# A change to a kernel

A Trainium2 kernel in raw Bass. Each change is traced through the code before it is run; then its result is given, and at the end why.

## The inputs

From the reference program:

~~~python
D_MODEL = 1024
BATCH = 1
SEQ = 1024
DEPTH = 1
CHUNK = 64
HEAD_DIM = 64
A_HEADS = 8
A_KV_HEADS = 2
A_GROUP = A_HEADS // A_KV_HEADS
A_WINDOW = 128
A_WIN_CHUNKS = A_WINDOW // CHUNK
REL_BUCKETS = 32
REL_MAX_DIST = 128
B_HEADS = 4
B_KEY_DIM = 64
B_VAL_DIM = 64
C_HEADS = 4
C_HEAD_DIM = 64
C_GROUPS = 2
C_STATE = 64
C_CONV = 4
D_HEADS = 4
D_QBLOCK = 128
N_BRANCH = 4
A_Q_W = A_HEADS * HEAD_DIM
A_KV_W = A_KV_HEADS * HEAD_DIM
B_K_W = B_HEADS * B_KEY_DIM
B_V_W = B_HEADS * B_VAL_DIM
C_INNER = C_HEADS * C_HEAD_DIM
C_BC_W = C_GROUPS * C_STATE
C_CONV_DIM = C_INNER + 2 * C_BC_W
D_W = D_HEADS * HEAD_DIM
IN_SPLITS = (A_Q_W, A_KV_W, A_KV_W, B_K_W, B_K_W, B_V_W, B_V_W, C_INNER, C_CONV_DIM, C_HEADS, D_W, D_W, D_W, D_HEADS, N_BRANCH * D_MODEL)
D_IN = sum(IN_SPLITS)
N_EXPERTS = 64
N_EXPERT_GROUPS = 8
TOPK_GROUPS = 4
TOP_K = 6
EXPERT_FF = 256
SHARED_FF = 256
ROUTED_SCALE = 2.5
MOE_BLOCK = 128
MOE_BLOCKS_PER_STEP = 8
DEEPNORM_ALPHA = (2.0 * DEPTH) ** 0.25
~~~

The reference program's inputs, by name, type and shape:

~~~text
x: float32 [1, 1024, 1024]
ln_in_g: float32 [1024]
ln_in_b: float32 [1024]
w_in: float32 [1, 1024, 7432]
a_sinks: float32 [1, 8]
rel_bias: float32 [32, 8]
b_lower_bounds: float32 [1, 256]
b_norm_w: float32 [1, 256]
c_conv_w: float32 [1, 4, 512]
c_conv_b: float32 [1, 512]
c_dt_bias: float32 [1, 4]
c_a_log: float32 [1, 4]
c_d_skip: float32 [1, 4]
c_norm_w: float32 [1, 256]
d_f_bias: float32 [1, 4]
w_br_a: float32 [1, 512, 1024]
w_br_b: float32 [1, 256, 1024]
w_br_c: float32 [1, 256, 1024]
w_br_d: float32 [1, 256, 1024]
w_out: float32 [1, 1024, 1024]
ln1_g: float32 [1, 1024]
ln1_b: float32 [1, 1024]
w_router: float32 [1, 1024, 64]
router_bias: float32 [1, 64]
w_exp_gate: float32 [1, 64, 1024, 256]
w_exp_up: float32 [1, 64, 1024, 256]
w_exp_down: float32 [1, 64, 256, 1024]
w_sh_gate: float32 [1, 1024, 256]
w_sh_up: float32 [1, 1024, 256]
w_sh_down: float32 [1, 256, 1024]
ln2_g: float32 [1, 1024]
ln2_b: float32 [1, 1024]
~~~

## The kernel

This version passes the check below. Parts that the changes do not touch are left out, as marked.

~~~python
from contextlib import ExitStack
import numpy as np
import concourse.bass as bass
from concourse import mybir
F32 = mybir.dt.float32
BF16 = mybir.dt.bfloat16
U32 = mybir.dt.uint32
I32 = mybir.dt.int32
ALU = mybir.AluOpType
ACT = mybir.ActivationFunctionType
AX = mybir.AxisListType
P = 128
D = 1024
T = 1024
KT = D // P
NT = T // P
HALF = 512
HD = 64
A_HEADS, A_PAIRS = 8, 4
WIN = 192
SUB = 16
NSUB = P // SUB
NE, TOPK, GROUPS, TOPG = 64, 6, 8, 4
FF = 256
OVER = 47
AHEAD = 1
NB = NE + AHEAD
ALPHA = 2.0 ** 0.25
# ... lines 29 to 35 stand in the diff
CDT, DQ, DK, DV, DF, GATE = 2560, 2564, 2820, 3076, 3332, 3336
HT0 = 0
YT0 = HT0 + KT * T
W0 = YT0 + 10 * T
SLOT = KT * 256
R1 = W0 + 2 * SLOT
R2 = R1 + 8192
R3 = R2 + 8192
WK = R3 + 6400
ARENA = WK + 5400
class Shared:
    pass
class Slot:
    def __init__(self, pieces, units):
        self.pieces, self.units = pieces, units
def bcast(ap, shape):
    return ap.to_broadcast(shape)
def setup(nc, ctx, ins):
    g = Shared()
    g.nc, g.ctx, g.ins = nc, ctx, ins
    def sb(name, shape, dt=F32):
        return ctx.enter_context(nc.sbuf_tensor(name, shape, dt))
    stage_sems = []
    def keep(name):
        return nc.alloc_semaphore(name=name)
    def sem(name):
        stage_sems.append(keep(name))
        return stage_sems[-1]
    def release():
        nc.clear_and_free_semaphores(stage_sems)
        stage_sems.clear()
        nc.all_engine_barrier()
    g.sb, g.sem, g.keep, g.release = sb, sem, keep, release
    g.arena = sb("arena", [P, ARENA])
    def region(at, *dims):
        n = int(np.prod(dims))
        assert at + n <= ARENA
        names = "abcd"[:len(dims)]
        ap = g.arena[:, at:at + n]
        if len(dims) == 1:
            return ap
        kw = {c: d for c, d in zip(names, dims)}
        return ap.rearrange(f"p ({' '.join(names)}) -> p {' '.join(names)}", **kw)
    g.region = region
    g.bank = ctx.enter_context(nc.psum_tensor("banks", [P, 8, HALF], F32))
    g.hT = region(HT0, KT, T)
    g.yT = region(YT0, 10, T)
    g.wslot = [region(W0 + i * SLOT, KT, 256) for i in range(2)]
    g.qA = region(R1, A_PAIRS, T)
    g.kA = region(R1 + 4096, 2, HD + T)
    g.vA = region(R1 + 4096 + 2 * (HD + T), NT, P)
    g.qB = region(R2, 2, T)
    g.fB = region(R2 + 2048, 2, T)
    g.igB = region(R2 + 4096, NT, 512)
    g.cX = region(R3, 4, T + 3)
    g.zC = region(R3 + 4 * (T + 3), NT, 256)
    g.qD = region(R1, 2, T)
    g.kD = region(R1 + 2048, 2, T)
    g.vD = region(R1 + 2048 + 4096, NT, 256)
    g.ident = sb("ident", [P, P])
    g.ident16 = sb("ident16", [P, P], BF16)
    g.neg_below = sb("neg_below", [P, P], BF16)
    g.neg_above = sb("neg_above", [P, P], BF16)
    g.g_in, g.b_in = sb("g_in", [P, KT]), sb("b_in", [P, KT])
    g.rows = sb("rows", [8, T])
    g.tok_rows = sb("tok_rows", [P, NT, 8])
    g.sinks = sb("sinks", [P, A_HEADS])
    g.dskip = sb("dskip", [P, 4])
    g.rowbias, g.rowlog = sb("rowbias", [8, 1]), sb("rowlog", [8, 1])
    g.lbB = sb("lbB", [P, 2])
    g.normB, g.normC = sb("normB", [P, 2]), sb("normC", [P, 2])
    g.convw, g.convb = sb("convw", [P, 4, 4]), sb("convb", [P, 4])
    g.relb, g.onehot = sb("relb", [32, A_HEADS]), region(YT0 + 9 * T, 256)[0:32]
    g.index, g.list, g.flag = sb("index", [P, 4, 4], U32), sb("list", [P, 4, 2]), sb("flag", [P, 1])
    g.row_to, g.pad_row = sb("row_to", [P, 4], U32), sb("pad_row", [P, 1])
    g.row, g.weight = sb("row", [P, 4, 1]), sb("weight", [P, 4])
    g.relwide = region(WK + 3584, A_HEADS, P)[0:32]
    g.const_ready, g.params = keep("const_ready"), keep("params")
    g.proj_ready, g.proj_read = keep("proj_ready"), keep("proj_read")
    g.w_loaded = [keep("w_loaded0"), keep("w_loaded1")]
    return g
def plan_slots(g):
# ... lines 118 to 127 left out
    def plain(dst):
        return lambda act, h, bank: [(dst[:, h * HALF:(h + 1) * HALF], bank)]
    def halves(dst, off):
        return lambda act, h, bank: [
            (dst[0:HD, 0, off + h * HALF:off + (h + 1) * HALF], bank[0:HD]),
            (dst[HD:P, 1, off + h * HALF:off + (h + 1) * HALF], bank[HD:P])]
# ... lines 134 to 157 left out
    g.slots_b = len(S)
# ... lines 159 to 162 left out
    gate_slots(g, 0, GATES_B)
    g.slots_c = len(S)
    gate_slots(g, GATES_B, GATES_B + GATES_C)
    g.slots_d = len(S)
    gate_slots(g, GATES_B + GATES_C, SPILLED, whole_units=False)
# ... lines 168 to 170 left out
    g.first_unit = [sum(len(s.units) for s in S[:n]) for n in range(len(S) + 1)]
    g.gate_unit = [u for u, (n, unit) in enumerate(g.U) if unit[4] is None]
    g.gate_number = {u: v for v, u in enumerate(g.gate_unit)}
    g.gates = g.nc.dram_tensor("gates", [4 * SPILLED, P, HALF], F32, kind="Internal").ap()
    g.spilled = g.keep("spilled")
# ... lines 176 to 182 left out
def load_slot(g, sp, n):
    if n >= 2:
        sp.wait_ge(g.proj_ready, g.first_unit[n - 1])
    for at, src in g.S[n].pieces:
        sp.dma_start(g.wslot[n % 2][:, :, at:at + src.shape[2]], src).then_inc(g.w_loaded[n % 2], 16)
# ... lines 188 to 194 left out
def project_part(g, pe, u, q, banks):
    n, (kind, col, width, at, _) = g.U[u]
    if u == g.first_unit[n] and q == 0:
# ... lines 198 to 201 left out
    if kind == "fm":
        mm = pe.matmul(bank[0:width], w[:, q, col:col + width], g.hT[:, q, at * HALF:(at + 1) * HALF],
# ... lines 204 to 213 left out
def read_unit(g, act, u, banks):
    n, (kind, col, width, at, place) = g.U[u]
    act.wait_ge(g.proj_ready, u + 1)
    bank = proj_bank(g, u, banks)
    for dst, src in place(act, at, bank if kind == "tm" else bank[0:width]):
        ins = act.activation(dst, src, ACT.Copy)
    ins.then_inc(g.proj_read, 1)
def filler(g, pe, first_slot, last_slot):
    parts = [(u, q) for u in range(g.first_unit[first_slot], g.first_unit[last_slot]) for q in range(KT)]
    def fill(n=None):
        n = len(parts) if n is None else n
        for u, q in parts[:n]:
            project_part(g, pe, u, q, (6, 7))
        del parts[:n]
    return fill
def stage_gate(g, act, u, staging):
    v = g.gate_number[u]
    act.wait_ge(g.proj_ready, u + 1)
    if v:
        act.wait_ge(g.spilled, 16 * v)
    act.activation(staging, proj_bank(g, u, (6, 7)), ACT.Copy).then_inc(g.proj_read, 1)
def stager(g, act, first_slot, last_slot, staging):
    units = list(range(g.first_unit[first_slot], g.first_unit[last_slot]))
    done = [0]
    def stage(n=None):
        n = len(units) if n is None else min(n, len(units))
        for u in units[done[0]:n]:
            if u in g.gate_number:
                stage_gate(g, act, u, staging)
            else:
                read_unit(g, act, u, (6, 7))
        done[0] = max(done[0], n)
    return stage
def spill_gates(g, sp, first_slot, last_slot, staging):
    for n in range(first_slot, last_slot):
        for u in range(g.first_unit[n], g.first_unit[n + 1]):
            if u in g.gate_number:
                sp.wait_ge(g.proj_read, u + 1)
                v = g.gate_number[u]
                sp.dma_start(g.gates[v], staging).then_inc(g.spilled, 16)
        load_slot(g, sp, n + 2)
    sp.wait_ge(g.spilled, 16 * (v + 1))
def norm_in_and_project(g):
# ... lines 257 to 275 left out
    n_units = g.first_unit[g.slots_a]
# ... lines 277 to 288 left out
    tok = [[g.hT[:, k, h * HALF:(h + 1) * HALF] for h in range(2)] for k in half]
    t1, t2 = g.region(R2 + 4096, 4, HALF), g.region(R2 + 6144, 4, HALF)
    t3, t4 = g.region(R3 + 2056, 4, HALF), g.region(R3 + 4 * (T + 3), 4, HALF)
    t3_late = g.region(YT0, 4, HALF)
# ... lines 293 to 304 left out
    def kept(n, r):
        a, b = g.block_out[n]
        place = {0: (a, 0), 1: (a, 0), 2: (a, 1), 5: (a, 1), 4: (b, 1), 3: (b, 0), 6: (b, 0)}[r]
        return place[0][:, place[1] * HALF:(place[1] + 1) * HALF]
# ... lines 309 to 318 left out
    with nc.Block() as block:
        @block.sync
        def _(sp):
            for m in range(4):
                sp.dma_start(x[:, m, :], xt[m]).then_inc(x_in[m], 16)
            load_slot(g, sp, 0)
            load_slot(g, sp, 1)
# ... lines 326 to 341 left out
            load_slot(g, sp, 2)
# ... lines 343 to 351 left out
            for n in range(3, g.slots_a + 2):
                if 0 <= n - 2 - g.blocks_from < N:
                    sp.wait_ge(prod, 7 * (n - 1 - g.blocks_from))
                load_slot(g, sp, n)
            sp.wait_ge(bias_in, 48)
        @block.gpsimd
        def _(pool):
# ... lines 359 to 363 left out
            pool.affine_select(out=g.ident[:], in_=g.ident[:], compare_op=ALU.not_equal, fill=1.0, base=0,
                               pattern=[[-1, P]], channel_multiplier=1).then_inc(g.const_ready, 1)
            pool.affine_select(out=g.ident16[:], in_=g.ident16[:], compare_op=ALU.not_equal, fill=1.0, base=0,
                               pattern=[[-1, P]], channel_multiplier=1).then_inc(g.const_ready, 1)
            pool.affine_select(out=g.neg_below[:], in_=g.neg_below[:], compare_op=ALU.is_ge, fill=NEG, base=0,
                               pattern=[[1, P]], channel_multiplier=-1).then_inc(g.const_ready, 1)
            pool.affine_select(out=g.neg_above[:], in_=g.neg_above[:], compare_op=ALU.is_ge, fill=NEG, base=0,
# ... lines 371 to 439 left out
        def _(act):
# ... lines 441 to 446 left out
            def turned(h):
                for k in range(0, KT, 2):
                    i = h * KT + k
                    act.wait_ge(xT_ready, i + 1)
                    act.activation(g.hT[:, k, h * HALF:(h + 1) * HALF], turn_bank(h, k), ACT.Identity,
# ... lines 452 to 457 left out
            for u in range(3):
                read_unit(g, act, u, banks)
            turned(1)
            read_unit(g, act, 3, banks)
# ... lines 462 to 468 left out
            for u in range(4, g.rows_unit):
                read_unit(g, act, u, banks)
# ... lines 471 to 484 left out
            for u in range(g.rows_unit, n_units):
                read_unit(g, act, u, banks)
        @block.vector
        def _(dve):
            def statistics(i):
                now = tile_group(i)
                for m in range(now.start, now.stop):
                    dve.wait_ge(x_in[m], 16)
                    for a in range(2):
                        dve.bn_stats(stats[:, m, a, :], x[:, m, a * HALF:(a + 1) * HALF]).then_inc(stat_done, 1)
# ... lines 495 to 507 left out
            def turned(h):
                for k in range(1, KT, 2):
                    i = h * KT + k
                    dve.wait_ge(xT_ready, i + 1)
                    dve.tensor_scalar(g.hT[:, k, h * HALF:(h + 1) * HALF], turn_bank(h, k),
# ... lines 513 to 693 left out
def mix_a(g):
# ... lines 695 to 712 left out
    def sync(sp):
        for n in range(g.slots_a, g.slots_b):
            load_slot(g, sp, n + 2)
    def tensor(pe):
# ... lines 717 to 749 left out
        fill = filler(g, pe, g.slots_a, g.slots_b)
        pe.wait_ge(masked, 4)
        for i in range(N + 5):
            if i < N:
                score(i)
            fill(1)
            if 2 <= i < N + 2:
                turn(i - 2)
            fill(1)
# ... lines 759 to 762 left out
        fill()
# ... lines 764 to 774 left out
                    in1=g.biasA[:, 4 * h + j, lo(m):], scale=0.125, scalar=g.sinks[:, 4 * h + j:4 * h + j + 1],
                    op0=ALU.add, op1=ALU.max, accum_out=maxA[:, m, h, j:j + 1]).then_inc(rowmax, 1)
            dve.wait_ge(rowmax, 2 * (u + 1))
            dve.tensor_scalar(negA[:, m, :, j], maxA[:, m, :, j], -1.0, None, ALU.mult).then_inc(negmax, 1)
        def turned(u):
            dve.wait_ge(pT_ready, u + 1)
            if u >= 2:
                dve.wait_ge(pv_done, u - 1)
            dve.tensor_copy(probsT[u % 2].rearrange("p a b n -> p (a b n)"),
                            bank[:, 2 + u % 2, :]).then_inc(pT_read, 1)
        def norm(m):
            dve.wait_ge(sink_exp, m + 1)
            dve.tensor_tensor(sumA[:, m], sumA[:, m], sinkA[:, m], ALU.add).then_inc(den_done, 1)
            dve.wait_ge(den_done, m + 1)
            dve.reciprocal(sumA[:, m], sumA[:, m]).then_inc(rden, 1)
            dve.wait_ge(rden, m + 1)
            dve.wait_ge(pv_done, 4 * (m + 1))
            if m:
                dve.wait_ge(yT_ready, m)
            dve.tensor_tensor(y.rearrange("p (h n) -> p h n", h=A_HEADS),
                              bank[:, 4 + m % 2, :].rearrange("p (h n) -> p h n", h=A_HEADS),
                              bcast(sumA[:, m].rearrange("p a b -> p (a b)").unsqueeze(2), [P, A_HEADS, HD]),
                              ALU.mult).then_inc(y_done, 1)
        for i in range(N + 4):
            if i < N:
                row_max(i)
                if i % 4 == 3:
                    m = i // 4
                    dve.wait_ge(negmax, i + 1)
                    dve.tensor_tensor(sinkA[:, m].rearrange("p a b -> p (a b)"), g.sinks[:],
                                      negA[:, m].rearrange("p a b -> p (a b)"), ALU.add).then_inc(sink_gap, 1)
            if 2 <= i < N + 2:
                turned(i - 2)
            if i >= 7 and (i - 7) % 4 == 0:
                norm((i - 7) // 4)
    def scalar(act):
        stage = stager(g, act, g.slots_a, g.slots_b, None)
        for u in range(N + 1):
            if u < N:
                m, j = divmod(u, 4)
                act.wait_ge(negmax, u + 1)
                for h in range(2):
                    p = probs[u % 2][:, h, HD + lo(m):]
                    act.activation(p, p, ACT.Exp, bias=negA[:, m, h, j:j + 1],
                                   accum_out=sumA[:, m, h, j:j + 1]).then_inc(probs_done, 1)
                if j == 3:
                    act.wait_ge(sink_gap, m + 1)
                    act.activation(sinkA[:, m], sinkA[:, m], ACT.Exp).then_inc(sink_exp, 1)
            stage(2 * u // KT)
            if u >= 9 and (u - 9) % 4 == 0:
                m = (u - 9) // 4
                read_yT(act, m)
        for m in range(NT - 2, NT):
            read_yT(act, m)
        stage()
    return mixer(sync, None, tensor, vector, scalar)
def mix_b(g):
    nc, sem, bank = g.nc, g.sem, g.bank
    N = 2 * NT
    key = g.region(YT0 + 6144, 2, T)
    gapsb = [g.region(YT0 + 8192 + 1024 * i, NSUB, P) for i in range(2)]
    o_all = g.region(WK, NT, 256)
    at = WK + 2048
    qz = [g.region(at + 1024 + 256 * i, 2, P) for i in range(2)]
    att = [g.region(at + 1536 + 256 * i, 2, P) for i in range(2)]
    expb = g.region(at + 2048, P)
    qdec = g.region(at + 2176, P)
    kdec = g.region(at + 2304, P)
    kdecT = g.region(at + 2432, P)
    state = g.region(at + 2560, 2, 2, HD)
    qgap = g.region(at + 2816, NSUB, SUB)
    sq = g.region(YT0 + 8192, NT, 256)
    ss = g.sb("ssB", [P, NT, 4])
    (cleared, gap, gap_min, gap_exp, kf, qg, qg_min,
     qg_exp, qz_done, expb_done, qdec_done, klast, kdec_done, att_ready, att_read, att_cut, kT_ready, kT_read, o_ready,
     o_read, u_ready, st_done, gt, tail, sse, ssq, n1, yT_ready, yT_read) = [
        sem("b_" + n) for n in (
            "cleared gap gap_min gap_exp kf qg qg_min "
            "qg_exp qz expb qdec klast kdec att_ready att_read att_cut kT_ready kT_read o_ready "
            "o_read u_ready state gt tail sse ssq n1 yT_ready yT_read").split()]
# ... lines 855 to 862 stand in the diff
    def mids(j, m):
        return g.fB[:, j, m * P + SUB // 2 - 1:(m + 1) * P:SUB]
    def cut(pool, u):
        pool.wait_ge(att_read, u + 1)
# ... lines 867 to 873 stand in the diff
            b = tile(g.fB[:, j, :], m)
            if u >= 2:
                pool.wait_ge(att_ready, u - 1)
            pool.tensor_tensor(gapsb[u % 2], bcast(mids(j, m).unsqueeze(2), [P, NSUB, P]),
                               bcast(b.unsqueeze(1), [P, NSUB, P]), ALU.subtract).then_inc(gap, 1)
        for u in range(2):
            subtract(u)
        pool.wait_ge(g.a_yT_read, NT)
        for i in range(2):
            pool.memset(qz[i], 0.0).then_inc(cleared, 1)
        pool.memset(state, 0.0).then_inc(cleared, 1)
        pool.wait_ge(cleared, 3)
        for u in range(N):
            if u >= 2:
                subtract(u)
            if u >= 1:
                cut(pool, u - 1)
        cut(pool, N - 1)
# ... lines 892 to 901 stand in the diff
            act.activation(gapsb[u % 2], gapsb[u % 2], ACT.Exp).then_inc(gap_exp, 1)
            act.wait_ge(qg_min, u + 1)
            act.activation(qgap, qgap, ACT.Exp).then_inc(qg_exp, 1)
        exps(0)
        read_beside()
        for u in range(N):
            m, j = divmod(u, 2)
            b, k = tile(g.fB[:, j, :], m), u % 2
            if u:
                act.wait_ge(st_done, 2 * u)
            act.activation(expb, b, ACT.Exp).then_inc(expb_done, 1)
            if u:
                act.wait_ge(kT_ready, u)
            act.activation(kdec, b, ACT.Exp, bias=b[:, P - 1:P], scale=-1.0).then_inc(klast, 1)
            act.wait_ge(att_ready, u + 1)
            if u >= 2:
                act.wait_ge(o_ready, u - 1)
            act.activation(att[k], bank[:, k, 0:256].rearrange("p (h n) -> p h n", h=2),
                           ACT.Copy).then_inc(att_read, 1)
            act.wait_ge(kT_ready, u + 1)
            if u:
                act.wait_ge(u_ready, u)
# ... lines 924 to 930 stand in the diff
        act.wait_ge(kdec_done, N)
        act.wait_ge(g.proj_read, g.first_unit[g.slots_b])
        act.activation(gt_buf, g_in, ACT.Tanh, scale=0.5).then_inc(gt, 1)
        read_beside()
        act.wait_ge(sse, 1)
        act.activation(ss[:], ss[:], ACT.Sqrt).then_inc(ssq, 1)
        read_beside()
        for m in range(NT):
            act.wait_ge(yT_ready, m + 1)
            for j in range(2):
                ins = act.activation(tile(g.yT[:, 4 + j, :], m), bank[:, m % 2, j * P:(j + 1) * P], ACT.Copy,
                                     scale=g.normB[:, j:j + 1])
            ins.then_inc(yT_read, 1)
        read_beside(len(beside))
    def vector(dve):
        dve.wait_ge(cleared, 3)
        def factors(u):
            m, j = divmod(u, 2)
            k = u % 2
            b, q, kk = tile(g.fB[:, j, :], m), tile(g.qB[:, j, :], m), tile(key[:, j, :], m)
            if u:
                dve.wait_ge(qz_done, 2 * u)
            dve.tensor_tensor(qgap, b.rearrange("p (i s) -> p i s", i=NSUB),
                              bcast(mids(j, m).unsqueeze(2), [P, NSUB, SUB]), ALU.subtract).then_inc(qg, 1)
            dve.wait_ge(gap, u + 1)
            dve.tensor_scalar(gapsb[k], gapsb[k], CLAMP, None, ALU.min).then_inc(gap_min, 1)
            dve.wait_ge(qg, u + 1)
            dve.tensor_scalar(qgap, qgap, CLAMP, None, ALU.min).then_inc(qg_min, 1)
            dve.wait_ge(gap_exp, u + 1)
            dve.tensor_tensor(gapsb[k], gapsb[k], bcast(kk.unsqueeze(1), [P, NSUB, P]), ALU.mult).then_inc(kf, 1)
            dve.wait_ge(qg_exp, u + 1)
            if u >= 2:
                dve.wait_ge(att_ready, u - 1)
            qf = qgap.rearrange("p i s -> p (i s)")
            dve.tensor_tensor(qz[k][0:HD, 0, :], qf[0:HD], q[0:HD], ALU.mult).then_inc(qz_done, 1)
            dve.tensor_tensor(qz[k][HD:P, 1, :], qf[HD:P], q[HD:P], ALU.mult).then_inc(qz_done, 1)
        factors(0)
        for u in range(N):
            m, j = divmod(u, 2)
            q, kk = tile(g.qB[:, j, :], m), tile(key[:, j, :], m)
            dve.wait_ge(expb_done, u + 1)
            if u:
                dve.wait_ge(o_ready, u)
            dve.tensor_tensor(qdec, expb, q, ALU.mult).then_inc(qdec_done, 1)
            dve.wait_ge(klast, u + 1)
            dve.tensor_tensor(kdec, kdec, kk, ALU.mult).then_inc(kdec_done, 1)
            if u + 1 < N:
                factors(u + 1)
            dve.wait_ge(u_ready, u + 1)
            dve.wait_ge(o_ready, u + 1)
            dve.wait_ge(qdec_done, u + 1)
            for h in range(2):
                r = slice(h * HD, (h + 1) * HD)
                dve.scalar_tensor_tensor(out=state[r, j, h, :], in0=state[r, j, h, :], scalar=expb[r, P - 1:P],
                                         in1=bank[r, 5, h * HD:(h + 1) * HD],
                                         op0=ALU.mult, op1=ALU.add).then_inc(st_done, 1)
        dve.wait_ge(o_read, NT)
        dve.wait_ge(kf, N)
        dve.tensor_tensor(sq, o_all, o_all, ALU.mult).then_inc(tail, 1)
        dve.wait_ge(tail, 1)
        dve.tensor_reduce(ss[:].rearrange("p m h -> p (m h)"),
                          sq.rearrange("p m (h n) -> p (m h) n", h=4), AX.X, ALU.add).then_inc(tail, 1)
        dve.wait_ge(tail, 2)
        dve.tensor_scalar(ss[:], ss[:], 1.0 / HD, RMS_EPS, ALU.mult, ALU.add).then_inc(sse, 1)
        dve.wait_ge(gt, 1)
        dve.scalar_tensor_tensor(out=gt_buf, in0=gt_buf, scalar=1.0, in1=g_in,
                                 op0=ALU.add, op1=ALU.mult).then_inc(tail, 1)
        dve.wait_ge(tail, 3)
        dve.scalar_tensor_tensor(out=o_all, in0=o_all, scalar=0.5, in1=gt_buf,
                                 op0=ALU.mult, op1=ALU.mult).then_inc(tail, 1)
        dve.wait_ge(ssq, 1)
        dve.reciprocal(ss[:], ss[:]).then_inc(tail, 1)
        dve.wait_ge(tail, 5)
        for m in range(NT):
            o = o_all[:, m, :].rearrange("p (h n) -> p h n", h=4)
            dve.tensor_tensor(o, o, bcast(ss[:, m, :].unsqueeze(2), [P, 4, HD]), ALU.mult).then_inc(n1, 1)
    def tensor(pe):
        fill = filler(g, pe, g.slots_b, g.slots_c)
        fill(10)
        pe.wait_ge(g.a_yT_read, NT)
        pe.wait_ge(g.proj_read, g.first_unit[g.slots_b])
        pe.wait_ge(cleared, 3)
        def scores(u):
            if u >= 2:
                pe.wait_ge(att_read, u - 1)
            pe.wait_ge(kf, u + 1)
            pe.wait_ge(qz_done, 2 * u + 2)
            out = bank[:, u % 2, 0:256].rearrange("p (h n) -> p h n", h=2)
            for i in range(NSUB):
                s = slice(i * SUB, (i + 1) * SUB)
                mm = pe.matmul(out[0:s.stop, :, s], gapsb[u % 2][:, i, 0:s.stop], qz[u % 2][:, :, s],
                               start=True, stop=True)
            mm.then_inc(att_ready, 1)
        def turn_key(u):
            pe.wait_ge(kdec_done, u + 1)
            if u:
                pe.wait_ge(kT_read, u)
            pe.transpose(bank[:, 2, 0:P], kdec, g.ident[:]).then_inc(kT_ready, 1)
        def outputs(u):
            m, j = divmod(u, 2)
            if j == 0 and m >= 2:
                pe.wait_ge(o_read, m - 1)
            pe.wait_ge(qdec_done, u + 1)
            if u:
                pe.wait_ge(st_done, 2 * u)
            out = bank[:, 3 + m % 2, j * P:(j + 1) * P]
            pe.matmul(out, qdec, state[:, j].rearrange("p h n -> p (h n)"), start=True, stop=True,
                      skip_group_check=True)
            pe.wait_ge(att_cut, u + 1)
            for h in range(2):
                c = (2 * j + h) * HD
                mm = pe.matmul(out[:, h * HD:(h + 1) * HD], att[u % 2][:, h, :], g.igB[:, m, c:c + HD],
                               start=False, stop=True, skip_group_check=True)
            mm.then_inc(o_ready, 1)
        def state_sum(u):
            m, j = divmod(u, 2)
            pe.wait_ge(kT_read, u + 1)
            if u:
                pe.wait_ge(st_done, 2 * u)
# ... lines 1050 to 1063 stand in the diff
                pe.wait_ge(yT_read, m - 1)
            for j in range(2):
                mm = pe.transpose(bank[:, m % 2, j * P:(j + 1) * P], o_all[:, m, j * P:(j + 1) * P], g.ident[:])
            mm.then_inc(yT_ready, 1)
            fill(1)
        fill()
    return mixer(sync, gpsimd, tensor, vector, scalar)
def mix_c(g):
    nc, sem, bank = g.nc, g.sem, g.bank
    xc = g.region(R2, 4, T)
    th = g.region(R2 + 4096, 4, T)
    cz = g.region(R2 + 4096, 2, T)
    o_all = g.region(YT0 + 8192, NT, 256)
    at = WK
    sp_rows, dec_rows, ab = g.region(at, T)[0:8], g.rows[:], g.region(at + 1024, T)[0:8]
    keep = g.region(at + 2048, T)[0:8]
    cols = g.region(at + 1024, NT, 2, 8)
    tm = g.region(at + 1152, 384)
    xdt, xdec = g.region(at + 1536, 256), g.region(at + 1792, 256)
    E = g.region(at + 2048, 4, P)
    att = g.region(at + 2560, 4, P)
    eb = g.region(at + 3072, 2, P)
    cdec = g.region(at + 3328, 2, P)
    state = g.region(at + 3584, 4, HD)
    skip = g.region(at + 3840, 256)
    sel = g.region(at + 4096, 256).bitcast(BF16).rearrange("p (h n) -> p h n", h=4)
    sel2 = g.region(at + 4352, P).bitcast(BF16).rearrange("p (h n) -> p h n", h=2)
    third = (slice(0, 8), slice(32, 40), slice(64, 72))
    pieces = g.region(R3, HALF).bitcast(BF16)
    middle, left = g.region(R3 + HALF, HALF).bitcast(BF16)[0:8], g.region(R3 + 1027, T)[0:8]
    neglog = g.sb("neglog", [8, 1])
    neg_row = g.sb("neg_row", [8, 1])[:]
    ss = g.sb("ssC", [P, NT, 2])
    names = ("z0 z1 z2 z3 z4 nl rowsd keepd summed split sel colsT colsr conv tanh silu cpad clear tmT tmr xdt "
             "rowsb eb0 CB E eb att cdec xdec y u st skip yr gt s1 s2 sq ss sse ssq ssr n1 yT yTr").split()
    s = {n: sem("c_" + n) for n in names}
    g.c_yT_read, g.c_squared = s["yTr"], s["ss"]
    z_all = g.region(R3 + 4 * (T + 3), 2048)
    gt_buf = g.region(R3, NT, 256)
    def tile(ap, m):
        return ap[:, m * P:(m + 1) * P]
    staging = g.region(WK + 4864, HALF)
    def sync(sp):
# ... lines 1107 to 1113 stand in the diff
        pool.memset(state, 0.0).then_inc(s["clear"], 1)
        pool.memset(sel[0:96], 0.0).then_inc(s["split"], 1)
        pool.memset(sel2[0:96], 0.0).then_inc(s["split"], 1)
        pool.wait_ge(s["conv"], 8)
        pool.memset(pieces[0:96], 0.0).then_inc(s["split"], 1)
        pool.wait_ge(s["summed"], 1)
        pool.wait_ge(s["split"], 3)
        pool.tensor_copy(pieces[third[0]], dec_rows).then_inc(s["split"], 1)
        pool.wait_ge(s["split"], 4)
        pool.tensor_tensor(left, dec_rows, pieces[third[0]], ALU.subtract).then_inc(s["split"], 1)
        pool.wait_ge(s["split"], 5)
        pool.tensor_copy(middle, left).then_inc(s["split"], 1)
        pool.wait_ge(s["split"], 6)
        pool.tensor_copy(pieces[third[1]], middle).then_inc(s["split"], 1)
        pool.wait_ge(s["split"], 7)
        pool.tensor_tensor(pieces[third[2]], left, middle, ALU.subtract).then_inc(s["split"], 1)
        pool.wait_ge(s["split"], 8)
        pool.wait_ge(s["silu"], 3)
        pool.wait_ge(s["clear"], 1)
        pool.memset(cz, 0.0).then_inc(s["clear"], 1)
        for m in range(NT):
            pool.wait_ge(s["tmr"], m + 1)
            if m:
                pool.wait_ge(s["yr"], m)
            pool.tensor_tensor(skip.rearrange("p (h n) -> p h n", h=4),
                               tm[:, 0:256].rearrange("p (h n) -> p h n", h=4),
                               bcast(g.dskip[:].unsqueeze(2), [P, 4, HD]), ALU.mult).then_inc(s["skip"], 1)
    def scalar(act):
        stage = stager(g, act, g.slots_c, g.slots_d, staging)
        act.activation(neglog[:], g.rowlog[:], ACT.Exp).then_inc(s["nl"], 1)
        act.wait_ge(s["z1"], 1)
        act.activation(ab, g.rows[:], ACT.Abs).then_inc(s["z2"], 1)
        act.wait_ge(s["z2"], 1)
        act.activation(ab, ab, ACT.Exp, scale=-1.0).then_inc(s["z2"], 1)
        act.wait_ge(s["z2"], 2)
        act.activation(ab, ab, ACT.Ln, bias=1.0).then_inc(s["z2"], 1)
        def tanh(i):
            act.wait_ge(s["conv"], 4 * (i + 1))
            act.activation(th[:, i, :], xc[:, i, :], ACT.Tanh).then_inc(s["tanh"], 1)
        stage(1)
        for i in range(3):
            tanh(i)
        stage(2)
        tanh(3)
        act.wait_ge(s["colsT"], 1)
        act.activation(cols[:, :, 0, :], bank[:, 5, 0:128].rearrange("p (m a r) -> p m a r", m=NT, a=2)[:, :, 0, :],
                       ACT.Copy).then_inc(s["colsr"], 1)
        act.activation(cols[:, :, 1, :], bank[:, 5, 0:128].rearrange("p (m a r) -> p m a r", m=NT, a=2)[:, :, 1, :],
                       ACT.Copy, scale=-1.0).then_inc(s["colsr"], 1)
        act.wait_ge(s["colsr"], 2)
        stage(4)
        for m in range(NT):
            act.wait_ge(s["tmT"], m + 1)
            if m:
                act.wait_ge(s["u"], m)
                act.wait_ge(s["skip"], m)
                act.wait_ge(s["xdt"], m)
            act.activation(tm, bank[:, 0, 0:384], ACT.Copy).then_inc(s["tmr"], 1)
            act.wait_ge(s["rowsb"], m + 1)
            if m:
                act.wait_ge(s["att"], m)
                act.wait_ge(s["xdec"], m)
            for h in range(4):
                act.activation(E[:, h, :], bank[:, 1, h * P:(h + 1) * P], ACT.Exp,
                               bias=cols[:, m, 1, h:h + 1]).then_inc(s["E"], 1)
            act.wait_ge(s["eb0"], m + 1)
            if m:
                act.wait_ge(s["cdec"], m)
                act.wait_ge(s["st"], 4 * m)
            act.activation(eb, bank[:, 2, 0:256].rearrange("p (r n) -> p r n", r=2), ACT.Exp).then_inc(s["eb"], 1)
            stage((40 + 4 * m) // 8)
        stage(9)
        act.wait_ge(g.proj_read, g.first_unit[g.slots_c])
        act.activation(gt_buf, g.zC, ACT.Tanh, scale=0.5).then_inc(s["gt"], 1)
        act.wait_ge(s["sse"], 1)
        act.activation(ss[:], ss[:], ACT.Sqrt).then_inc(s["ssq"], 1)
        stage(10)
        for m in range(NT):
            act.wait_ge(s["yT"], m + 1)
            for j in range(2):
# ... lines 1194 to 1197 left out
    def vector(dve):
# ... lines 1199 to 1213 left out
        dve.wait_ge(g.proj_read, g.first_unit[g.slots_b])
# ... lines 1215 to 1296 left out
    def tensor(pe):
        fill = filler(g, pe, g.slots_c, g.slots_d)
        fill(22)
# ... lines 1300 to 1305 left out
        fill(14)
# ... lines 1307 to 1311 left out
        for m in range(NT):
# ... lines 1313 to 1331 left out
            fill(1)
# ... lines 1333 to 1336 left out
            fill(2)
# ... lines 1338 to 1353 left out
            fill(1)
            pe.wait_ge(s["xdec"], m + 1)
            pe.matmul(bank[:, 5, 0:256], tm[:, 256:384], xdec, start=True, stop=True).then_inc(s["u"], 1)
        fill(20)
        for m in range(NT):
# ... lines 1359 to 1364 left out
            fill(1)
        fill()
    return mixer(sync, gpsimd, tensor, vector, scalar)
def mix_d(g):
# ... lines 1369 to 1386 left out
    gate = 4 * (SPILLED - GATES_D)
    half = slice(0, 4), slice(4, 8)
    tok = [[g.hT[:, k, h * HALF:(h + 1) * HALF] for h in range(2)] for k in half]
    t1, t2 = g.region(R3 + 2056, 4, HALF), g.region(R2 + 3072, 4, HALF)
    t3, t4 = g.region(R2 + 5120, 4, HALF), g.region(R3 + 4 * (T + 3), 4, HALF)
    mixed = [[g.region(a, 4, P) for a in at] for at in ((R3, R3 + 512, R3 + 1024), (R2, R2 + 512, WK + 4352))]
    kept = [g.region(a, HALF) for a in (R2 + 7168, R2 + 7680, R3 + 1536, WK + 4864)]
# ... lines 1394 to 1401 left out
    def sync(sp):
# ... lines 1403 to 1410 left out
        for n in range(GATES_D):
            v = gate + 4 * n
            sp.wait_ge(s["joined"], 3 * (first + n) + 1)
            sp.dma_start(g.gates[v], kept[0]).then_inc(g.spilled, 16)
            sp.wait_ge(s["crossed"], first + n + 1)
            sp.dma_start(g.gates[v + 3], kept[2]).then_inc(g.spilled, 16)
            sp.wait_ge(s["joined"], 3 * (first + n) + 3)
            sp.dma_start(g.gates[v + 1], kept[1]).then_inc(g.spilled, 16)
            sp.wait_ge(s["copied"], 4 * (first + n) + 4)
            sp.dma_start(g.gates[v + 2], kept[3]).then_inc(g.spilled, 16)
# ... lines 1421 to 1425 left out
    def gpsimd(pool):
# ... lines 1427 to 1441 left out
        for n in range(GATES_D):
# ... lines 1443 to 1445 left out
            if n + 2 < GATES_D:
                pool.wait_ge(s["crossed"], first + n + 1)
                mix_weights(n + 2)
    def gate_part(pe, n, r, k):
# ... lines 1450 to 1454 left out
        if k == 0:
            if r == 0:
                loaded(pe, n)
                pe.wait_ge(*((s["joined"], 3 * (first + n)) if n else (g.proj_read, g.first_unit[g.slots_d] - 1)))
            elif r == 1:
                pe.wait_ge(*((s["copied"], 4 * (first + n)) if n else (g.proj_read, g.first_unit[g.slots_d])))
# ... lines 1461 to 1471 left out
    def tensor(pe):
        parts = [(n, r, k) for n in range(GATES_D) for r in range(7) for k in range(4)]
        def fill(count, point):
            for n, r, k in parts[:count]:
                gate_part(pe, n, r, k)
            del parts[:count]
            done[point] = 7 * GATES_D - (len(parts) + 3) // 4
        fill(16, "start")
        pe.wait_ge(g.c_yT_read, NT)
        def score(t):
# ... lines 1482 to 1485 left out
            for a in range(0, n, HALF):
                z = min(n, a + HALF)
                for e in range(2):
                    pe.matmul(bank[:, 2 * e + a // HALF, 0:z - a], g.qD[rows_of(e), c, i * P:n],
# ... lines 1490 to 1493 left out
        def turn(t):
            n = t // 2 + 1
            for k, tiles in enumerate(groups(t)):
                if k:
                    fill(2, ("turn", t, k))
# ... lines 1499 to 1518 left out
        for t in range(N):
            left = len(parts) // (N - t)
            score(t)
            fill(4, ("score", t))
            fill(4, ("weigh", t))
            turn(t)
            fill(max(left - 8 - 2 * (len(groups(t)) - 1), 2) if t + 1 < N else len(parts), ("values", t))
            values(t)
    def vector(dve):
# ... lines 1528 to 1536 left out
        def join(point):
            for x in range(joined[0], done[point]):
                n, r = divmod(x, 7)
                if r in (1, 3, 5):
                    dve.wait_ge(s["prod"], 7 * first + x + 1)
                    if r == 3:
                        dve.wait_ge(g.spilled, 16 * (gate + 4 * n))
# ... lines 1544 to 1585 left out
    def scalar(act):
        copied = [0]
        def copy(point):
            for x in range(copied[0], done[point]):
                n, r = divmod(x, 7)
                if r % 2 == 0:
                    act.wait_ge(s["prod"], 7 * first + x + 1)
                    if r == 0:
                        act.wait_ge(g.spilled, 16 * (gate + 4 * n))
# ... lines 1595 to 1618 left out
def merge(g):
# ... lines 1620 to 1622 left out
    unit = {v: g.first_unit[g.slots_merge] + v - S for v in range(S, N)}
    order = sorted(range(N), key=lambda v: (v + 0.5) / S if v < S else (v - S) / (N - S))
    wbr, merged = g.region(WBR, 10, D), g.region(MERGED, KT, T)
    sig = [g.region(WOUT + KT * D + HALF * i, HALF) for i in range(3)]
# ... lines 1627 to 1637 left out
    with nc.Block() as block:
        @block.sync
        def _(sp):
# ... lines 1641 to 1643 left out
            for p, v in enumerate(order):
                if p == 0:
                    sp.wait_ge(g.spilled, 16 * S)
# ... lines 1647 to 1654 left out
        def _(pe):
# ... lines 1656 to 1658 left out
            for p, v in enumerate(order):
# ... lines 1660 to 1665 left out
                for k in tiles[b]:
                    mm = pe.matmul(bank[:, 4 + p % 2, :], wbr[:, k, j * P:(j + 1) * P],
                                   g.yT[:, k, h * HALF:(h + 1) * HALF],
# ... lines 1669 to 1695 left out
        def _(pool):
            begun = set()
            pool.wait_ge(g.spilled, 16 * S)
            for p, v in enumerate(order):
                j, b, h = place(v)
                pool.wait_ge(s["prod"], p + 1)
                dst = merged[:, j, h * HALF:(h + 1) * HALF]
# ... lines 1703 to 1714 left out
def norm_and_route(g, w):
# ... lines 1716 to 1724 left out
    at = LISTS
# ... lines 1726 to 1739 left out
    at = SHARED + 8704
# ... lines 1741 to 1743 left out
    before, ones = take(P // 2).bitcast(BF16), take(P // 2).bitcast(BF16)
# ... lines 1745 to 1803 left out
    def tensor(pe, lists):
        def mix(m, h):
            if m >= 2:
                pe.wait_ge(s["sum"], m)
            for k in range(KT):
                if m == 0 and h == 0 and k == WOUT_K:
                    pe.wait_ge(s["wout"], 16 * (KT - WOUT_K))
                mm = pe.matmul(bank[:, mix_bank(m) + h, :], merged[:, k, m * P:(m + 1) * P], wout[k][:, h * HALF:(h + 1) * HALF],
# ... lines 1812 to 1862 left out
        def down(m):
# ... lines 1864 to 1866 left out
            for h in range(2):
                for k in range(2):
                    mm = pe.matmul(bank[:, 6 + h, :], hidT[:, k, :], wdn[:, k, h * HALF:(h + 1) * HALF],
# ... lines 1870 to 1913 left out
    def vector(dve, select, index, turned_first):
# ... lines 1915 to 1919 left out
        def norm(m):
# ... lines 1921 to 1926 left out
            for h in range(2):
                dve.bn_stats(stats[:, h, :], z[:, h * HALF:(h + 1) * HALF]).then_inc(s["st"], 1)
# ... lines 1929 to 2084 left out
    def gpsimd(pool, gather):
# ... lines 2086 to 2097 left out
        pool.affine_select(out=before, in_=before, compare_op=ALU.is_gt, fill=0.0, base=0,
# ... lines 2099 to 2136 left out
def load_expert(g, sp, e, slot=None, sems=None):
    slot = e % 4 if slot is None else slot
    s = (sems or g.exp_in)[slot]
    at = RING[slot]
# ... lines 2141 to 2144 left out
def experts(g):
# ... lines 2146 to 2187 left out
    with nc.Block() as block:
# ... lines 2189 to 2274 left out
        def _(dve):
# ... lines 2276 to 2310 left out
            def result(i, c):
# ... lines 2312 to 2315 left out
                dve.tensor_scalar(w.y[c % 2][:, HALF:], bank[:, 5, :], g.weight[:, c % 4:c % 4 + 1], None,
                                  ALU.mult).then_inc(s["yb"], 1)
            def rest_result(n):
                dve.wait_ge(v["free"], n)
                dve.wait_ge(v["down"], n)
                dve.tensor_scalar(w.y[0][:, HALF:], bank[:, 5, :], g.weight[:, 0:1], None,
# ... lines 2322 to 2387 left out
        def _(act):
# ... lines 2389 to 2396 left out
            def result(i, c):
# ... lines 2398 to 2401 left out
                act.activation(w.y[c % 2][:, 0:HALF], bank[:, 4, :], ACT.Copy,
                               scale=g.weight[:, c % 4:c % 4 + 1]).then_inc(s["ya"], 1)
            def rest_result(n):
                act.wait_ge(v["free"], n)
                act.wait_ge(v["down"], n)
                act.activation(w.y[0][:, 0:HALF], bank[:, 4, :], ACT.Copy, scale=g.weight[:, 0:1]).then_inc(v["ya"], 1)
# ... lines 2408 to 2476 left out
    at = [0]
# ... lines 2478 to 2542 left out
def down_products(g, pe, hidT, slot):
    _, wdn = expert_weights(g, slot)
    for h in range(2):
        for k in range(2):
            mm = pe.matmul(g.bank[:, 4 + h, :], hidT[:, k, :], wdn[:, k, h * HALF:(h + 1) * HALF],
# ... lines 2548 to 2551 left out
def finish(g, ended):
# ... lines 2553 to 2555 left out
    at = RING[0]
# ... lines 2557 to 2575 left out
    def vector(dve):
        def first_tile():
            dve.wait_ge(sum_in[0], 16)
            for h in range(2):
                dve.bn_stats(stats[:, h, :], z[:, 0, h * HALF:(h + 1) * HALF]).then_inc(s["st"], 1)
# ... lines 2581 to 2672 left out
~~~

## The check

Each version is built for the chip and then run in the instruction-level simulator with its race detector on. The run must end, and the outputs must be finite and agree with the reference within bounds. A version can fail by a data race, a semaphore race, a deadlock, NaN or inf, wrong values, a read of memory that it has not written, or a refusal by the build. The simulator fills memory that was never written with NaN and refuses most reads of bytes that still belong to an earlier tile.

## Change 1, to the kernel above

~~~diff
--- before.py
+++ after.py
@@ -29,7 +29,7 @@
 ROUTED_SCALE = 2.5
 LN_EPS, RMS_EPS = 1e-5, 1e-6
 NEG = -1e30
-GATES_B, GATES_C, GATES_D = 1, 3, 11
+GATES_B, GATES_C, GATES_D = 0, 3, 12
 SPILLED = GATES_B + GATES_C + GATES_D
 CLAMP = 80.0
 AQ, AK, AV, BQ, BF, BI, BG, CZ, CX, CB = 0, 512, 640, 768, 1024, 1280, 1536, 1792, 2048, 2304
@@ -855,8 +855,6 @@
     g.b_yT_read = yT_read
     g_in = g.igB[:, :, 256:512]
     gt_buf = g.region(YT0 + 6144, NT, 256)
-    staging = g.region(at, HALF)
-    gates_from = g.first_unit[g.slots_c - GATES_B]
     beside = list(range(g.first_unit[g.slots_b], g.first_unit[g.slots_c]))
     def tile(ap, m):
         return ap[:, m * P:(m + 1) * P]
@@ -867,7 +865,8 @@
         pool.affine_select(out=att[u % 2], in_=att[u % 2], compare_op=ALU.is_ge, fill=0.0, base=0,
                            pattern=[[0, 2], [1, P]], channel_multiplier=-1).then_inc(att_cut, 1)
     def sync(sp):
-        spill_gates(g, sp, g.slots_b, g.slots_c, staging)
+        for n in range(g.slots_b, g.slots_c):
+            load_slot(g, sp, n + 2)
     def gpsimd(pool):
         def subtract(u):
             m, j = divmod(u, 2)
@@ -892,10 +891,7 @@
     def scalar(act):
         def read_beside(n=1):
             for u in beside[:n]:
-                if u < gates_from:
-                    read_unit(g, act, u, (6, 7))
-                else:
-                    stage_gate(g, act, u, staging)
+                read_unit(g, act, u, (6, 7))
             del beside[:n]
         def exps(u):
             act.wait_ge(gap_min, u + 1)
@@ -924,7 +920,7 @@
             act.activation(kdecT, bank[:, 2, 0:P], ACT.Copy).then_inc(kT_read, 1)
             if u + 1 < N:
                 exps(u + 1)
-            read_beside()
+            read_beside((10 + 6 * (u + 1)) // 8 - (10 + 6 * u) // 8)
             if j:
                 act.wait_ge(o_ready, u + 1)
                 act.activation(o_all[:, m, :], bank[:, 3 + m % 2, 0:256], ACT.Copy).then_inc(o_read, 1)
@@ -1050,14 +1046,14 @@
             pe.matmul(bank[:, 5, 0:P], kdecT, g.igB[:, m, j * P:(j + 1) * P],
                       start=True, stop=True).then_inc(u_ready, 1)
         for u in range(N):
-            fill(4)
+            fill(2)
             scores(u)
             turn_key(u)
             fill(1)
             state_sum(u)
             fill(3)
             outputs(u)
-        fill(16)
+        fill(14)
         for m in range(NT):
             pe.wait_ge(n1, m + 1)
             if m >= 2:
@@ -1107,7 +1103,6 @@
         spill_gates(g, sp, g.slots_c, g.slots_d, staging)
     def gpsimd(pool):
         pool.wait_ge(g.b_yT_read, NT)
-        pool.wait_ge(g.spilled, 16 * 4 * GATES_B)
         pool.memset(keep, 1.0).then_inc(s["keepd"], 1)
         pool.wait_ge(s["keepd"], 1)
         pool.memset(keep[0:4, 0:T:P], 0.0).then_inc(s["keepd"], 1)
~~~

### Trace

1. Hunks in order.
   - Constants: `GATES_B` 1→0, `GATES_D` 11→12. `SPILLED` stays 15. This moves slot boundaries `slots_c`, `slots_d`, and `gate` in `mix_d`.
   - `mix_b` setup: `staging` (WK+2048, 512 words) and `gates_from` go.
   - `mix_b` sync: `spill_gates` is replaced by plain `load_slot(g, sp, n + 2)`.
   - `read_beside`: always `read_unit`, banks 6 and 7, `proj_read`.
   - `mix_b` scalar loop: one read per trip becomes a computed count.
   - `mix_b` tensor: `fill(4)`→`fill(2)`, `fill(16)`→`fill(14)`.
   - `mix_c` gpsimd: the wait on `spilled` for `64 * GATES_B / 4 * 4` (64 before, 0 now) goes.

2. Unit count. The old fills were 10 + 16·(4+1+3) + 16 + 8 = 162 before the final `fill()`. The new ones are 10 + 16·6 + 14 + 8 = 128, exactly 16 units of 8 parts. Four gate units fewer than 20 fits, as a spilled gate takes four units (`4 * SPILLED`). The lines that define the other `mix_b` slots (159 to 162) are left out, so 16 is inferred. The closing `fill()` and `read_beside(len(beside))` absorb any difference.

3. Does each read find a finished unit without a cycle? Before the loop PE issues 10 parts: unit 0 whole, unit 1 two parts. ACT reads unit 0.
   - Trip u=0: (16)//8 − (10)//8 = 2−1 = 1 read; PE has issued 16 parts, so unit 1 is complete.
   - Trip 1: 22//8−16//8 = 0.
   - Trip 2: 28//8−2 = 1; PE at 28, unit 2 complete.
   - Trip 8: 64//8−58//8 = 8−7 = 1; unit 7 complete at exactly part 64.
   - Trip 15: 106//8−100//8 = 13−12 = 1; unit 12 complete at part 104.
   The reads total 13, units 0 to 12.

4. ACT's read in trip u needs at most PE's `fill(3)` of trip u. PE passes `state_sum(u)` only with `kT_read >= u+1`, which ACT increments before `exps(u+1)` and the read. `outputs(u)` comes after the fill, so its wait on `att_cut` cannot hold it. No cycle there.

5. The other direction: PE starting unit k with two alternating banks needs unit k−2 read. The wait line (198 to 201) is left out, but two banks imply it. At the end of trip u PE is inside unit k = (10+6(u+1))//8; ACT before its trip-u read has (10+6u)//8 reads, at least k−1. For u=8, k=8, 7 reads done. For u=15, PE enters unit 13 needing 12 reads, and 12 were done after trip 14. `scores(u)` after `fill(2)` needs no more: for u=15 it stands at part 102, unit 12, needing 11.

6. ACT's `exps(u+1)` before the read: it waits on `gap_min`, `qg_min`. DVE `factors(u+1)` waits on `gap`, `gap_exp`, and `att_ready >= u`, which comes from `scores(u-1)`. None depends on trip u's later fill. This closes.

7. Tail. `fill(14)` takes PE 106→120: unit 13 and 14 complete. Unit 14 needs 13 reads, done in trip 15. ACT then reads unit 13 after the tanh and unit 14 after the sqrt. DVE's `o_read`, `sse` and `ssq` chain never waits on PE fills. The eight `fill(1)` finish unit 15, which needs unit 13 read; ACT reads that without waiting on `yT_ready`. ACT reads unit 15 after the last `yT_read`. No deadlock.

8. Is any read now too late for its consumer? Units 13 and 14 now follow the loop, and unit 15 is copied after `yT_read`, so `b_yT_read` no longer covers it. Its destination is presumably `zC` or one of `qD`, `kD`, `vD`. For `zC`, ACT in `mix_c` has `act.wait_ge(g.proj_read, g.first_unit[g.slots_c])` before reading it. For D operands, PE waits `pe.wait_ge(g.c_yT_read, NT)`, and those increments come after that same ACT wait. DVE's wait on `first_unit[slots_b]` is a boundary that did not move. DVE readers of `zC` lie in left-out lines.

9. Is any write too early? The old cumulative count was u+2; the new one is never greater, so no destination is overwritten sooner than before.

10. Weights. `mix_b` sync now loads slots `slots_b+2` to `slots_c+1`. Each is held by `proj_ready >= first_unit[n-1]`, which means slot n−2 has been consumed. The gate store and the final `spilled` wait of `mix_b` guarded only `staging` there, which no longer exists.

11. Removed Pool wait. `keep` at WK+2048..3072 overlapped the old staging. Remaining `mix_b` tiles begin at WK+3072 (`qz[0]`) and `o_all` ends at WK+2048, so those words have no `mix_b` user. `b_yT_read` still precedes the memset.

12. First gate of `mix_c` now has v=0, so `stage_gate` takes no `spilled` wait. Its `staging` is WK+4864..5376, and `mix_b` had `qgap` at WK+2048+2816 = WK+4864, 128 words. Is ACT's write ordered after DVE's last read of `qgap`? DVE increments `qz_done` to 32 on the last reads; PE `scores(15)` waits for 32 before the matmuls that raise `att_ready` to 16; ACT waited `att_ready >= 16` in trip 15. That chain closes it.

13. Spill numbering. `mix_c` gates are v=0..11; stores raise `spilled` to 192, and `sp.wait_ge(g.spilled, 16 * (v + 1))` asks 192. With v≥1 each staging waits 16·v, and each next store waits the next staging, so counts never mix two in flight. `mix_c` fills: 22+14+8·4+20+8 = 96 = 12 units, unchanged; the shift of four keeps bank parity.

14. `mix_d`: `gate = 4*(15−12) = 12`, first wait 16·12 = 192, matching. Parts are 12·28 = 336 in place of 308; `left = len(parts) // (N - t)` and `done[point]` adapt. DVE and ACT take exactly the products finished at each point. The mixing double buffer goes by n. The start slot `slots_d` is one lower, so its weight-slot parity flips; `load_slot` uses `n % 2` of the absolute index, but `loaded` and `mix_weights` are left out, so their parity cannot be checked here.

15. `merge` uses `S` = 15 and waits 16·S in a scheme whose total number of gates is unchanged; the number of slots ahead of `slots_merge` is the same (one less, one more).

16. Weighing. No printed line gives a fault. The riskiest new access is ACT's unguarded first write of `staging` over `qgap`, closed by the `qz_done`→`att_ready` chain. The late copy of unit 15 is next, closed by the `proj_read` wait at `slots_c`. The remaining doubt is slot parity and left-out waits in `mix_d`. The forecast is a pass.

Verdict before the run: it passes the check (chance of passing: 83 in 100).

### Result

The version passed the check. It also gave the right result on a Trainium2 chip.

## Why change 1 passed

A near version deadlocked:

~~~text
DeadlockException: Deadlock detected!
simulate(): machine quiescent with 20 timeline(s) still parked — deadlock:
  core 0 I-1016: parked on SemWait { wait: SyncWait { sync_type: semaphore, id: 102, ant_name: Some("proj_ready"), wait_mode: sem_ge_imm, wait_value: Some(18), wait_reg: None }, receive_overhead_ns: 0 }
  core 0 I-1200: parked on SemWait { wait: SyncWait { sync_type: semaphore, id: 181, ant_name: Some("b_att_read"), wait_mode: sem_ge_imm, wait_value: Some(4), wait_reg: None }, receive_overhead_ns: 35 }
[cut]
~~~

From that version to this one:

~~~diff
--- before.py
+++ after.py
@@ -921,5 +921,5 @@
             if u + 1 < N:
                 exps(u + 1)
-            read_beside()
+            read_beside((10 + 6 * (u + 1)) // 8 - (10 + 6 * u) // 8)
             if j:
                 act.wait_ge(o_ready, u + 1)
~~~

The tightest place is the pacing of ACT's reads against PE's fills in `mix_b`. Since PE now fills 2+1+3 = 6 parts a trip after the first 10, it has 10+6(u+1) at the end of trip u. `read_beside((10 + 6 * (u + 1)) // 8 - (10 + 6 * u) // 8)` reads only units whose eight parts are complete by then: 16 parts and 2 reads in trip 0, 106 parts and 13 reads in trip 15.

The near version has `read_beside()`, one read every trip. In trip 2 ACT wants a fourth unit, 32 parts, while PE ends trip 2 with 28. `fill(2)` makes 30. `turn_key(3)` then waits for `kdec_done` 4, which needs `klast` 4, which ACT issues only in trip 3. That closes the cycle.

The message fits: `proj_ready` 18 is likely SP's wait in `load_slot` for slot `slots_b + 2`, and ACT's `act.wait_ge(g.proj_ready, u + 1)` for that fourth unit asks the same 18, which puts `first_unit[slots_b]` at 14 (inferred). `b_att_read` 4 is likely Pool's `cut` for trip 3, since ACT stopped after its third increment. The message names no engines.

The rule comes from the code: a queue that blocks on a unit must not itself owe what the filling queue needs to finish it.

The trace in hindsight. The forecast was right. Steps 3 to 5 decided it: their counts (16, 22, 28, 64, 106 parts; 13 reads) recount correctly, and step 4 gives the ordering that the near version breaks. Step 12's `qz_done` to `att_ready` chain holds too.
Step 7 is false where it says that the `o_read`, `sse` and `ssq` chain never waits on PE fills: ACT raises `o_read` after its reads in the loop and `ssq` after the read of unit 13, and those reads wait for PE's fills. No cycle follows, since `fill(14)` stands before PE's first wait on `n1`.
Step 15 is false: "`merge` uses `S` = 15 and waits 16·S". The definition of `S` is left out, but `g.gates` has `4 * SPILLED` = 60 entries and the printed stores raise `spilled` to 12·16 + 48·16 = 960, so `S` is likely 60; 16·15 = 240 would be met after three stores of `mix_d`.
Steps 2, 5, 8, 14 and 15 rested partly on left-out lines: the 16 units, the bank wait, unit 15's destination, slot parity. The pass settles for the checked run that none fails.

To carry over. When fills per trip on PE are cut, recount for each trip the parts issued against the reads that ACT makes in that trip, and check whether PE can reach the missing part without something that ACT issues only after the read.
